# Loading the first token block of x in two column halves, with the opening transposes, warm-up matmuls and first projection wait adjusted to it

A Trainium2 kernel in raw Bass, reviewed for correctness before it was run.

## The reference

~~~python
import jax, jax.numpy as jnp
from jax import lax
import numpy as np
D_MODEL = 1024
BATCH = 1
SEQ = 256
DEPTH = 1
CHUNK = 64
ATTN_HEADS = 8
ATTN_KV_HEADS = 2
HEAD_DIM = 64
ATTN_WIDTH = ATTN_HEADS * HEAD_DIM
KV_WIDTH = ATTN_KV_HEADS * HEAD_DIM
ATTN_SCALE = HEAD_DIM ** -0.5
IDX_HEADS = 4
IDX_DIM = 64
IDX_ROPE_DIM = 32
IDX_SCALE = (IDX_HEADS ** -0.5) * (IDX_DIM ** -0.5)
IDX_TOPK_MAX = 256
QUERY_BLOCK = 128
POOL_GROUPS = 4
POOL_WINDOWS = (2, 4, 8, 16)
POOL_WIDTH = 512
POOL_GROUP_DIM = POOL_WIDTH // POOL_GROUPS
N_EXPERTS = 32
TOP_K = 4
EXPERT_DIM = D_MODEL
SWIGLU_ALPHA = 1.702
SWIGLU_LIMIT = 7.0
EXPERT_BLOCK = 256
ROPE_THETA = 10000.0
NORM_EPS = 1e-6
IN_SPLITS = (ATTN_WIDTH, KV_WIDTH, KV_WIDTH, IDX_HEADS * IDX_DIM, IDX_DIM, IDX_HEADS, POOL_WIDTH, D_MODEL, D_MODEL)
IN_WIDTH = ATTN_WIDTH + 2 * KV_WIDTH + IDX_HEADS * IDX_DIM + IDX_DIM + IDX_HEADS + POOL_WIDTH + 2 * D_MODEL
kernel_name = "hybrid_dsa_pool_moe_block"
def rms_norm(x, g):
    xf = x.astype(jnp.float32)
    y = xf * lax.rsqrt(jnp.mean(xf * xf, axis=-1, keepdims=True) + NORM_EPS)
    return (y * g.astype(jnp.float32)).astype(x.dtype)
def layer_norm(x, g, b):
    xf = x.astype(jnp.float32)
    mu = jnp.mean(xf, axis=-1, keepdims=True)
    var = jnp.mean(jnp.square(xf - mu), axis=-1, keepdims=True)
    y = (xf - mu) * lax.rsqrt(var + NORM_EPS)
    return (y * g.astype(jnp.float32) + b.astype(jnp.float32)).astype(x.dtype)
def rope(x, positions):
    d = x.shape[-1]
    inv_freq = ROPE_THETA ** (-jnp.arange(0, d, 2, dtype=jnp.float32) / d)
    ang = positions.astype(jnp.float32)[:, :, None, None] * inv_freq
    cos, sin = jnp.cos(ang), jnp.sin(ang)
    xf = x.astype(jnp.float32)
    x1, x2 = xf[..., : d // 2], xf[..., d // 2:]
    return jnp.concatenate([x1 * cos - x2 * sin, x2 * cos + x1 * sin], axis=-1).astype(x.dtype)
def dsa_attention(q, k, v, q_idx, k_idx, w_idx):
    b, s = q.shape[0], q.shape[1]
    n_sel = min(IDX_TOPK_MAX, s // 4)
    n_blocks = s // QUERY_BLOCK
    groups = ATTN_HEADS // ATTN_KV_HEADS
    key_pos = jnp.arange(s, dtype=jnp.int32)
    k_idx_f = k_idx.astype(jnp.float32)
    def to_blocks(a):
        return jnp.moveaxis(a.reshape((b, n_blocks, QUERY_BLOCK) + a.shape[2:]), 1, 0)
    q_b = to_blocks(q.reshape(b, s, ATTN_KV_HEADS, groups, HEAD_DIM))
    qi_b = to_blocks(q_idx)
    w_b = to_blocks(w_idx)
    starts = jnp.arange(n_blocks, dtype=jnp.int32) * QUERY_BLOCK
    def block_fn(args):
        qb, qib, wb, t0 = args
        t = t0 + jnp.arange(QUERY_BLOCK, dtype=jnp.int32)
        chunk_end = (t // CHUNK + 1) * CHUNK
        logits = jnp.einsum('bthd,bsd->bths', qib.astype(jnp.float32), k_idx_f)
        score = jnp.einsum('bths,bth->bts', jax.nn.relu(logits), wb.astype(jnp.float32)) * IDX_SCALE
        admissible = key_pos[None, :] < chunk_end[:, None]
        score = jnp.where(admissible[None], score, -jnp.inf)
        _, sel = lax.top_k(score, n_sel)
        valid = sel < chunk_end[None, :, None]
        k_sel = jax.vmap(lambda kk, ii: kk[ii])(k, sel)
        v_sel = jax.vmap(lambda vv, ii: vv[ii])(v, sel)
        att = jnp.einsum('btrgd,btnrd->btrgn', qb.astype(jnp.float32), k_sel.astype(jnp.float32)) * ATTN_SCALE
        att = jnp.where(valid[:, :, None, None, :], att, -jnp.inf)
        prob = jax.nn.softmax(att, axis=-1)
        return jnp.einsum('btrgn,btnrd->btrgd', prob.astype(v.dtype), v_sel)
    out = lax.map(block_fn, (q_b, qi_b, w_b, starts))
    return jnp.moveaxis(out, 0, 1).reshape(b, s, ATTN_WIDTH)
def multiscale_pool(p, pool_mix_w, pool_scale):
    b, s, _ = p.shape
    pf = p.astype(jnp.float32).reshape(b, s, POOL_GROUPS, POOL_GROUP_DIM)
    csum = jnp.concatenate([jnp.zeros_like(pf[:, :1]), jnp.cumsum(pf, axis=1)], axis=1)
    t = jnp.arange(s, dtype=jnp.int32)
    means = []
    for g, w in enumerate(POOL_WINDOWS):
        lo = jnp.maximum(t + 1 - w, 0)
        cnt = jnp.minimum(t + 1, w).astype(jnp.float32)
        means.append((csum[:, 1:, g] - csum[:, lo, g]) / cnt[None, :, None])
    mean = jnp.stack(means, axis=2)
    mixed = (mean - pf).astype(p.dtype)
    mixed = jnp.einsum('bsgc,gcd->bsgd', mixed, pool_mix_w)
    return mixed.reshape(b, s, POOL_WIDTH) * pool_scale
def moe_ffn(h, router_w, router_b, w_gate_up, b_gate_up, w_down, b_down):
    b, s, d = h.shape
    n_tok = b * s
    hf = h.reshape(n_tok, d)
    logits = (hf @ router_w + router_b).astype(jnp.float32)
    top_vals, top_idx = lax.top_k(logits, TOP_K)
    gates = jax.nn.softmax(top_vals, axis=-1)
    n_assign = n_tok * TOP_K
    expert_flat = top_idx.reshape(-1)
    token_flat = jnp.arange(n_assign, dtype=jnp.int32) // TOP_K
    gate_flat = gates.reshape(-1)
    order = jnp.argsort(expert_flat)
    e_sorted = expert_flat[order]
    counts = jnp.bincount(expert_flat, length=N_EXPERTS)
    group_start = jnp.cumsum(counts) - counts
    padded = (counts + EXPERT_BLOCK - 1) // EXPERT_BLOCK * EXPERT_BLOCK
    pad_end = jnp.cumsum(padded)
    pad_start = pad_end - padded
    dest = pad_start[e_sorted] + (jnp.arange(n_assign, dtype=jnp.int32) - group_start[e_sorted])
    n_blocks = -(-(n_assign + N_EXPERTS * (EXPERT_BLOCK - 1)) // EXPERT_BLOCK)
    n_rows = n_blocks * EXPERT_BLOCK
    slot_token = jnp.full((n_rows,), n_tok, jnp.int32).at[dest].set(token_flat[order])
    slot_gate = jnp.zeros((n_rows,), jnp.float32).at[dest].set(gate_flat[order])
    block_expert = jnp.minimum(
        jnp.searchsorted(pad_end, jnp.arange(n_blocks, dtype=jnp.int32) * EXPERT_BLOCK, side='right'),
        N_EXPERTS - 1)
    h_pad = jnp.concatenate([hf, jnp.zeros((1, d), hf.dtype)], axis=0)
    def run_block(args):
        tok, e = args
        xb = h_pad[tok]
        gu = xb @ w_gate_up[e] + b_gate_up[e]
        gate = jnp.minimum(gu[:, :EXPERT_DIM], SWIGLU_LIMIT)
        up = jnp.clip(gu[:, EXPERT_DIM:], -SWIGLU_LIMIT, SWIGLU_LIMIT)
        act = gate * jax.nn.sigmoid(SWIGLU_ALPHA * gate) * (up + 1.0)
        return act @ w_down[e] + b_down[e]
    out = lax.map(run_block, (slot_token.reshape(n_blocks, EXPERT_BLOCK), block_expert))
    out = out.reshape(n_rows, d) * slot_gate[:, None].astype(out.dtype)
    y = jax.ops.segment_sum(out, slot_token, num_segments=n_tok + 1)[:n_tok]
    return y.reshape(b, s, d)
def setup_inputs(seed: int = 0) -> dict:
    key = jax.random.key(seed)
    ks = jax.random.split(key, 24)
    L = DEPTH
    def normal(k, shape, scale):
        return jax.random.normal(k, shape, jnp.float32) * scale
    x = normal(ks[0], (BATCH, SEQ, D_MODEL), 1.0)
    offsets = jax.random.randint(ks[1], (BATCH, 1), 0, 16, dtype=jnp.int32) * CHUNK
    positions = jnp.arange(SEQ, dtype=jnp.int32)[None, :] + offsets
    return {
        "x": x,
        "positions": positions,
        "norm1_g": 1.0 + normal(ks[2], (L, D_MODEL), 0.05),
        "w_in": normal(ks[3], (L, D_MODEL, IN_WIDTH), D_MODEL ** -0.5),
        "q_norm_g": 1.0 + normal(ks[4], (L, HEAD_DIM), 0.05),
        "k_norm_g": 1.0 + normal(ks[5], (L, HEAD_DIM), 0.05),
        "idx_k_norm_g": 1.0 + normal(ks[6], (L, IDX_DIM), 0.05),
        "idx_k_norm_b": normal(ks[7], (L, IDX_DIM), 0.05),
        "w_branch_attn": normal(ks[8], (L, ATTN_WIDTH, D_MODEL), ATTN_WIDTH ** -0.5),
        "pool_mix_w": normal(ks[9], (L, POOL_GROUPS, POOL_GROUP_DIM, POOL_GROUP_DIM), POOL_GROUP_DIM ** -0.5),
        "pool_scale": 1.0 + normal(ks[10], (L, POOL_WIDTH), 0.05),
        "w_branch_pool": normal(ks[11], (L, POOL_WIDTH, D_MODEL), POOL_WIDTH ** -0.5),
        "w_out": normal(ks[12], (L, D_MODEL, D_MODEL), D_MODEL ** -0.5),
        "norm2_g": 1.0 + normal(ks[13], (L, D_MODEL), 0.05),
        "router_w": normal(ks[14], (L, D_MODEL, N_EXPERTS), D_MODEL ** -0.5),
        "router_b": normal(ks[15], (L, N_EXPERTS), 0.01),
        "w_gate_up": normal(ks[16], (L, N_EXPERTS, D_MODEL, 2 * EXPERT_DIM), D_MODEL ** -0.5),
        "b_gate_up": normal(ks[17], (L, N_EXPERTS, 2 * EXPERT_DIM), 0.02),
        "w_down": normal(ks[18], (L, N_EXPERTS, EXPERT_DIM, D_MODEL), EXPERT_DIM ** -0.5),
        "b_down": normal(ks[19], (L, N_EXPERTS, D_MODEL), 0.02),
    }
def reference(x, positions, norm1_g, w_in, q_norm_g, k_norm_g, idx_k_norm_g, idx_k_norm_b,
              w_branch_attn, pool_mix_w, pool_scale, w_branch_pool, w_out, norm2_g,
              router_w, router_b, w_gate_up, b_gate_up, w_down, b_down):
    b, s, _ = x.shape
    split_at = np.cumsum(IN_SPLITS)[:-1].tolist()
    for l in range(DEPTH):
        h = rms_norm(x, norm1_g[l])
        proj = h @ w_in[l]
        q, k, v, qi, ki, wi, pool_in, gate_a, gate_p = jnp.split(proj, split_at, axis=-1)
        q = rope(rms_norm(q.reshape(b, s, ATTN_HEADS, HEAD_DIM), q_norm_g[l]), positions)
        k = rope(rms_norm(k.reshape(b, s, ATTN_KV_HEADS, HEAD_DIM), k_norm_g[l]), positions)
        v = v.reshape(b, s, ATTN_KV_HEADS, HEAD_DIM)
        qi = qi.reshape(b, s, IDX_HEADS, IDX_DIM)
        qi = jnp.concatenate([rope(qi[..., :IDX_ROPE_DIM], positions), qi[..., IDX_ROPE_DIM:]], axis=-1)
        ki = layer_norm(ki, idx_k_norm_g[l], idx_k_norm_b[l])[:, :, None, :]
        ki = jnp.concatenate([rope(ki[..., :IDX_ROPE_DIM], positions), ki[..., IDX_ROPE_DIM:]], axis=-1)[:, :, 0]
        attn = dsa_attention(q, k, v, qi, ki, wi)
        pooled = multiscale_pool(pool_in, pool_mix_w[l], pool_scale[l])
        merged = (jax.nn.sigmoid(gate_a) * (attn @ w_branch_attn[l])
                  + jax.nn.sigmoid(gate_p) * (pooled @ w_branch_pool[l]))
        x = x + merged @ w_out[l]
        h2 = rms_norm(x, norm2_g[l])
        x = x + moe_ffn(h2, router_w[l], router_b[l], w_gate_up[l], b_gate_up[l], w_down[l], b_down[l])
    return x
_drawn_inputs = setup_inputs
def setup_inputs(seed=0):
    import zlib
    import numpy as np
    out = dict(_drawn_inputs(seed))
    spreads = {}
    factors = {'q_norm_g': 2.762, 'b_gate_up': 5.549, 'b_down': 6.459}
    for name, (base, spread) in spreads.items():
        noise = np.random.default_rng([zlib.crc32(name.encode()), seed]).standard_normal(out[name].shape)
        drawn = base * np.exp(spread * noise) if base else spread * noise
        out[name] = __import__('jax').numpy.asarray(drawn.astype(out[name].dtype))
    for name, factor in factors.items():
        out[name] = (out[name] * factor).astype(out[name].dtype)
    return out
~~~

## The kernel before

This version passed the check below.

Parts that the change does not touch are left out, as marked.

~~~python
import concourse.bass as bass
from concourse import mybir
from contextlib import ExitStack
P = 128
SEQ = 256
D = 1024
NB = SEQ // P
KC = D // P
HEADS, KV, HD = 8, 2, 64
IH, ID, IROPE = 4, 64, 32
CHUNK = 64
N_SEL = 64
GROUPS, PW = 4, 512
WINDOWS = (2, 4, 8, 16)
E, TOPK = 32, 4
T = 64
PAIRS = E // 2
BANK = 512
C_Q, C_K, C_QI, C_KI, C_POOL, C_GA, C_GP = 0, 512, 768, 1024, 1092, 1604, 2628
IN_W = 3652
EPS = 1e-6
SCALE = HD ** -0.5
IDX_SCALE = (IH ** -0.5) * (ID ** -0.5)
ALPHA, LIMIT = 1.702, 7.0
K_IDENT, K_TRI, K_ONES, K_IOTA, K_INVF = 0, 128, 256, 384, 448
K_W = 480
R_QG, R_KG, R_IG, R_IB, R_RB = 0, 64, 128, 192, 256
R_W = 288
P_G1, P_PS, P_G2 = 0, 8, 12
P_W = 20
GU_SLOTS, DN_SLOTS = 8, 2
SLOTS = GU_SLOTS + DN_SLOTS
HALVES = 12
PRE_UNITS = 24
EARLY = 5
UW = 4096
HW = 2048
NEG_MASK = -3.0e38
REPL = -3.4e38
PAD = -3.39e38
BIG_RANK = 1.0e6
TWO_PI = 6.283185307179586
MAGIC = 12582912.0
# ... lines 44 to 49 left out
def block_kernel(nc, x_d, pos_d, w_in, w_a, w_b, w_out, mix_d, router_d, w_gu, w_dn, b_dn,
                 consts_d, bands_d, rows_d, cols_d, bgu_d, out_d):
    f32, i32 = mybir.dt.float32, mybir.dt.int32
    ALU = mybir.AluOpType
    ACT = mybir.ActivationFunctionType
    AX = mybir.AxisListType.X
    ctx = ExitStack()
    with ctx:
        def sb(name, width, dt=f32, parts=P):
            return ctx.enter_context(nc.sbuf_tensor(name, [parts, width], dt))
        def sem(name):
            return ctx.enter_context(nc.semaphore(name))
# ... lines 62 to 118 left out
        PT = [ptb[:, 0:1024].rearrange("p (k h q) -> p k h q", k=1, h=HEADS),
# ... lines 120 to 135 left out
        bank = [ctx.enter_context(nc.psum_tensor(f"bank{j}", [P, BANK], f32)) for j in range(8)]
        PAIR_BANKS = [(0, 1), (2, 3), (4, 5)]
        TB = [bank[6], bank[7]]
        SUM = [[bank[4], bank[0]], [bank[5], bank[1]]]
        GB, DB, TU, XY, SB = bank[0:2], bank[2], [bank[3], bank[6]], bank[4:6], bank[7]
# ... lines 141 to 145 left out
        dn_used = [sem(f"dn_used{j}") for j in range(DN_SLOTS)]
        bgu_in, g2_in, turned_ready, turned_read = sem("bgu_in"), sem("g2_in"), sem("turned_ready"), sem("turned_read")
        x_in = [sem("x_in0"), sem("x_in1")]
        filled = sem("filled")
        ident_in, cols_in, small_in, late_in = sem("ident_in"), sem("cols_in"), sem("small_in"), sem("late_in")
        rw_in, bd_in = sem("rw_in"), sem("bd_in")
        dve_step = sem("dve_step")
        xn_ready = sem("xn_ready")
        t_ready = sem("t_ready")
        t_read = [sem("t_read0"), sem("t_read1")]
        job_ready, job_read = sem("job_ready"), sem("job_read")
        ms_ready, root_ready = sem("ms_ready"), sem("root_ready")
        trig_arg, trig_ready = sem("trig_arg"), sem("trig_ready")
        roped = sem("roped")
        relu_ready, relu_used = sem("relu_ready"), sem("relu_used")
        mixedT_ready = sem("mixedT_ready")
        att_masked, att_exp, prob_ready = sem("att_masked"), sem("att_exp"), sem("prob_ready")
        merged_ready, x2_ready = sem("merged_ready"), sem("x2_ready")
        lg_ready, ex_ready, gates_ready = sem("lg_ready"), sem("ex_ready"), sem("gates_ready")
        n_ready = sem("n_ready")
        chosen_ready = sem("chosen_ready")
        gatesT_ready, gatesT_read = sem("gatesT_ready"), sem("gatesT_read")
        out_done = sem("out_done")
        count_ready, count_read = sem("count_ready"), sem("count_read")
        sel_ready, selg_ready, rank_down = sem("sel_ready"), sem("selg_ready"), sem("rank_down")
        gu_done = [gu_used[3], gu_used[7]]
        gu_copied = [sem(f"gu_copied{h}") for h in range(2)]
        clipped = sem("clipped")
        last_in = [sem(f"last_in{r}") for r in range(3)]
        first_used, first_in = sem("first_used"), sem("first_in")
        last_copied, sum_done, out_ready = sem("last_copied"), sem("sum_done"), [sem(f"out_ready{h}") for h in range(2)]
        sig_ready, act_ready = sem("sig_ready"), sem("act_ready")
        up_ready, prod_ready = sem("up_ready"), sem("prod_ready")
        d_done, d_copied = dn_used[1], sem("d_copied")
        JOBS = ["T0", "T1", "S", "X0", "X1", "Y0", "Y1", "Y2", "Y3"]
        done = {j: sem(f"{j}_done") for j in JOBS}
        read = {j: sem(f"{j}_read") for j in JOBS}
        groups = [(C_K, 290), (C_K + 290, 290), (C_Q, 512), (C_POOL, 512),
                  (C_GA, 512), (C_GA + 512, 512), (C_GP, 512), (C_GP + 512, 512)]
        def pre_unit_src(u):
            if u < 16:
                c0, n = groups[u // 2]
                k0 = 4 * (u % 2)
                return w_in[k0 * P:(k0 + 4) * P, c0:c0 + n].rearrange("(k p) n -> p k n", p=P), n * 4
            w, r0 = [(w_b, 16), (w_a, 18), (w_out, 20)][0 if u < 18 else 1 if u < 20 else 2]
            r = (u - r0) * 2 * P
            return w[r:r + 2 * P, :].rearrange("(k p) n -> p k n", p=P), 2 * D
        def gu_src(e, i):
            return w_gu[bass.ds(e * D + i * 2 * P, 2 * P), :].rearrange("(p k) n -> p (k n)", k=2)
        def dn_src(e, j):
            return w_dn[bass.ds(e * D + j * 4 * P, 4 * P), :].rearrange("(p k) n -> p (k n)", k=4)
        (TJ_X, TJ_K, TJ_QI, TJ_KI, TJ_L0, TJ_L1, TJ_Q, TJ_MIX, TJ_POOL, TJ_S0, TJ_S1,
         TJ_P0, TJ_P1, TJ_O, TJ_M, TJ_H2, TJ_R, TJ_RANK) = (
            0, 4, 5, 6, 7, 9, 11, 19, 23, 13, 15, 21, 25, 29, 31, ((35, 36), (38, 40)), (37, 41), (39, 42))
        BJ_WB, BJ_WA, BJ_WO = 8, 10, 12
        def short_read(eng, n):
            eng.wait_ge(t_read[0], (n + 1) // 2)
            eng.wait_ge(t_read[1], n // 2)
        LAST_OF_BRANCH = {17: 2 * (BJ_WB + NB), 19: 2 * (BJ_WA + NB), 23: 2 * (BJ_WO + NB)}
        block = ctx.enter_context(nc.Block())
        @block.sync
        def _(sp):
            sp.dma_start(x[:, 0, :], x_d[0:P, :]).then_inc(x_in[0], 16)
            def unit_free(u):
                if u < 16 and u % 2 == 1:
                    sp.wait_ge(job_ready, u + 1)
                elif u in LAST_OF_BRANCH:
                    sp.wait_ge(job_ready, LAST_OF_BRANCH[u])
                else:
                    sp.wait_ge(unit_used[u % HALVES], u // HALVES + 1 if u % 2 == 0 else 1)
            def pre_unit(u):
                s = u % HALVES
                if u >= HALVES:
                    unit_free(u - HALVES)
                src, w = pre_unit_src(u)
                k = 4 if u < 16 else 2
                sp.dma_start(v3(half[s][:, 0:w], k), src).then_inc(unit_in[s], 16)
            def load_gu(i, e):
                sp.dma_start(gu_slot[i][:, :], gu_src(e, i % 4)).then_inc(gu_in[i], 16)
            def load_dn(j, e):
                sp.dma_start(dn_slot[j][:, :], dn_src(e, j)).then_inc(dn_in[j], 16)
            def halves_used(s):
                for u in (2 * s, 2 * s + 1):
                    unit_free(HALVES + u)
            pre_unit(0)
            sp.dma_start(x[:, 1, :], x_d[P:2 * P, :]).then_inc(x_in[1], 16)
            for u in range(1, PRE_UNITS):
                pre_unit(u)
            for j in range(DN_SLOTS):
                sp.sem_inc(dn_in[j], 16)
            for s in range(2):
                halves_used(s)
                load_gu(s, 0)
            sp.wait_ge(t_ready, TJ_O + 2)
            load_gu(2, 0)
            load_gu(3, 0)
            halves_used(2)
            load_gu(4, 1)
            sp.wait_ge(job_ready, 2 * (BJ_WB + NB))
            load_gu(5, 1)
            halves_used(3)
            load_gu(6, 1)
            sp.wait_ge(job_ready, 2 * (BJ_WA + NB))
            load_gu(7, 1)
            for j in range(DN_SLOTS):
                halves_used(4 + j)
                load_dn(j, 0)
            def gates_a(expert, used, first=0, end=4):
                for i in range(first, end):
                    sp.wait_ge(gu_used[i], used)
                    load_gu(i, expert)
            def gates_b(expert, used, first=0, end=4):
                for i in range(first, end):
                    sp.wait_ge(gu_used[4 + i], used)
                    load_gu(4 + i, expert + 1)
            def downs_a(expert, used):
                for j in range(DN_SLOTS):
                    sp.wait_ge(dn_used[j], used)
                    load_dn(j, expert)
            def downs_b(expert, used):
                for j in range(DN_SLOTS):
                    sp.wait_ge(dn_used[j], used)
                    load_dn(j, expert + 1)
            sp.wait_ge(first_used, 1)
            sp.dma_start(gu_slot[0][:, 0:HW], gu_src(2, 0)[:, 0:HW]).then_inc(first_in, 16)
            sp.wait_ge(gu_used[0], 1)
            sp.dma_start(gu_slot[0][:, HW:UW], gu_src(2, 0)[:, HW:UW]).then_inc(gu_in[0], 16)
            gates_a(2, 1, 1, 4)
            gates_b(2, 1)
            downs_b(0, 2)
            for p in range(2, EARLY):
                ahead = EARLY - p
                gates_a(2 * p, p, 0, ahead)
                downs_a(2 * p - 2, 2 * p - 1)
                gates_a(2 * p, p, ahead, 4)
                gates_b(2 * p, p, 0, ahead)
                downs_b(2 * p - 2, 2 * p)
                gates_b(2 * p, p, ahead, 4)
            sp.wait_ge(n_ready, 1)
            n = sp.value_load(n_t[0:1, 0:1], min_val=PAIRS, max_val=4 * PAIRS)
            downs_a(2 * EARLY - 2, 2 * EARLY - 1)
            with sp.Fori(EARLY - 1, n - 1) as it:
                here, q, q2, q3 = sp.snap(2 * ((it + 1) % PAIRS)), sp.snap(it + 1), sp.snap(2 * it + 2), sp.snap(2 * it + 3)
                gates_a(here, q)
                downs_b(sp.snap(2 * (it % PAIRS)), q2)
                gates_b(here, q)
                downs_a(here, q3)
            last = sp.snap(n + 0)
            sp.wait_ge(gu_used[0], last)
            sp.dma_start(gu_slot[0][:, :], dn_src(E - 1, 0)).then_inc(last_in[0], 16)
            sp.wait_ge(gu_used[1], last)
            for r in range(2):
                sp.dma_start(gu_slot[1][:, HW * r:HW * r + HW], dn_src(E - 1, 1)[:, HW * r:HW * r + HW]).then_inc(last_in[1 + r], 16)
            for b in range(NB):
                for h in range(2):
                    sp.wait_ge(out_ready[h], b + 1)
                    sp.dma_start(out_d[b * P:(b + 1) * P, 512 * h:512 * h + 512], x[:, b, 512 * h:512 * h + 512]).then_inc(out_done, 16)
            sp.wait_ge(out_done, 64)
        @block.gpsimd
        def _(pool_e):
            pool_e.wait_ge(unit_in[0], 16)
            pool_e.dma_start(consts[:, P:K_W], consts_d[:, P:K_W]).then_inc(small_in, 16)
            pool_e.dma_start(rows[:, :], rows_d.to_broadcast([P, R_W])).then_inc(small_in, 16)
            pool_e.dma_start(posi[:, :], pos_d).then_inc(small_in, 16)
            pool_e.wait_ge(unit_in[2], 16)
            pool_e.dma_start(bands_t, bands_d).then_inc(late_in, 16)
            pool_e.dma_start(mixw, mix_d.rearrange("g c d -> c g d")).then_inc(late_in, 16)
            pool_e.dma_start(bgu_t[:, :], bgu_d).then_inc(bgu_in, 16)
            for k in range(2):
                for m in range(2):
                    pool_e.dma_start(g2_t[64 * m:64 * m + 64, k:KC:2],
                                     cols_d[k:P:2, P_G2 + m:P_G2 + KC:2], allow_slow_non_contiguous=True).then_inc(g2_in, 16)
            pool_e.wait_ge(t_ready, TJ_M + 4)
            for h in range(2):
                pool_e.dma_start(bd_sb[E * h:E * h + E, :], b_dn[:, 512 * h:512 * h + 512]).then_inc(bd_in, 16)
            pool_e.wait_ge(merged_ready, NB)
            pool_e.dma_start(rw, router_d.rearrange("(k p) e -> p k e", p=P)).then_inc(rw_in, 16)
        @block.scalar
        def _(act):
            def root(col, n, which):
                act.wait_ge(ms_ready, which)
                nc.scalar.activation(small[:, col:col + n], small[:, col:col + n], ACT.Sqrt).then_inc(root_ready, 1)
            act.dma_start(ident, consts_d[:, 0:P]).then_inc(ident_in, 16)
            act.dma_start(cols[:, :], cols_d).then_inc(cols_in, 16)
            for s in (*gu_copied, act_ready, d_copied, d_copied, read["T0"], read["T1"], read["S"]):
                act.sem_inc(s, 1)
            for b in range(NB):
                act.wait_ge(x_in[b], 16)
                nc.scalar.activation(xn[:, b, :], x[:, b, :], ACT.Square, accum_out=small[:, 128 + b:129 + b]).then_inc(xn_ready, 1)
            root(128, 2, 1)
            act.wait_ge(trig_arg, 2)
            nc.scalar.activation(sin_t, angs[1], ACT.Sin).then_inc(trig_ready, 1)
            nc.scalar.activation(cos_t, angs[3], ACT.Sin).then_inc(trig_ready, 1)
            act.wait_ge(root_ready, 2)
            def job(j, dst):
                for b in range(NB):
                    act.wait_ge(job_ready, 2 * j + b + 1)
                    n = groups[j][1]
                    src = bank[PAIR_BANKS[j % 3][b]][:, 0:n]
                    nc.scalar.activation(dst[:, b, :], src, ACT.Copy, scale=small[:, 128 + b:129 + b]).then_inc(job_read, 1)
            def gate_job(j, dst, half):
                for b in range(NB):
                    act.wait_ge(job_ready, 2 * j + b + 1)
                    src = bank[PAIR_BANKS[j % 3][b]][:, :]
                    nc.scalar.activation(dst[:, b, half * 512:half * 512 + 512], src, ACT.Sigmoid,
                                         scale=small[:, 128 + b:129 + b]).then_inc(job_read, 1)
            def tcopy(j, dst, n=BANK, func=ACT.Copy):
                act.wait_ge(t_ready, j + 1)
                src = TB[j % 2][:, 0:n]
                if len(dst.shape) == 3:
                    src = v3(src, dst.shape[1])
                if len(dst.shape) == 4:
                    src = v4(src, dst.shape[1], dst.shape[2])
                nc.scalar.activation(dst, src, func).then_inc(t_read[j % 2], 1)
            job(0, kvx[:, :, 0:290])
            job(1, kvx[:, :, 290:580])
            root(132, 6, 2)
            job(2, qq)
            root(140, 16, 3)
            job(3, pool)
            tcopy(TJ_K, kT.rearrange("p k (b t) -> p b k t", b=NB))
            tcopy(TJ_QI, qiT.rearrange("p k (b t) -> p b k t", b=NB))
            tcopy(TJ_KI, kiT_t[:, :], SEQ)
            for par in range(2):
                tcopy(TJ_L0 + par, relu[:, par::2, 0:P], 2 * P, ACT.Relu)
            act.wait_ge(relu_used, 1)
            for par in range(2):
                tcopy(TJ_L1 + par, relu[:, par::2, :], BANK, ACT.Relu)
            gate_job(4, siga, 0)
            for b in range(NB):
                tcopy(TJ_Q + b, qT[:, :, b * P:b * P + P])
            gate_job(5, siga, 1)
            for b in range(NB):
                act.wait_ge(att_masked, b + 1)
                for h in range(HEADS):
                    nc.scalar.activation(att[b][:, h, :], att[b][:, h, :], ACT.Exp,
                                         bias=small[:, 156 + 8 * b + h:157 + 8 * b + h],
                                         accum_out=small[:, 172 + 8 * b + h:173 + 8 * b + h]).then_inc(att_exp, 1)
                if b == 0:
                    for j in range(2):
                        tcopy(TJ_MIX + j, mixedT[:, 2 * j:2 * j + 2, :])
            gate_job(6, sigp, 0)
            tcopy(TJ_P0, PT[0][:, 0, 0:4, :])
            tcopy(TJ_P1, PT[1][:, 0, 0:4, :])
            tcopy(TJ_P1 + 2, PT[1][:, 1, 0:4, :])
            gate_job(7, sigp, 1)
            for b in range(NB):
                tcopy(TJ_O + b, attnT[:, :, b * P:b * P + P])
            for j in (0, 2):
                tcopy(TJ_M + j, hT[:, 0:4, (j // 2) * P:(j // 2) * P + P])
            for b in range(NB):
                act.wait_ge(x2_ready, 2 * b + 2)
                nc.scalar.activation(xn[:, b, :], x[:, b, :], ACT.Square, accum_out=small[:, 128 + b:129 + b]).then_inc(xn_ready, 1)
                root(128 + b, 1, 4 + b)
                act.wait_ge(root_ready, 10 + 2 * b - 2)
                act.wait_ge(xn_ready, NB + 2 * b + 1)
                nc.scalar.activation(xn[:, b, :], x[:, b, :], ACT.Copy, scale=small[:, 128 + b:129 + b]).then_inc(xn_ready, 1)
            for b in range(NB):
                act.wait_ge(lg_ready, b + 1)
                nc.scalar.activation(rr[:, 128 + 32 * b:160 + 32 * b], rr[:, 40 * b:40 * b + E], ACT.Exp,
                                     bias=small[:, 190 + b:191 + b]).then_inc(ex_ready, 1)
            act.wait_ge(gatesT_ready, 1)
            nc.scalar.activation(gatesT, SB[0:2 * E, 0:SEQ], ACT.Copy).then_inc(gatesT_read, 1)
            def copy_gu(e, through, acted):
                act.wait_ge(gu_done[e], through)
                act.wait_ge(act_ready, acted)
                nc.scalar.activation(gu_sb[:, 0:512], GB[0][:, :], ACT.Copy).then_inc(gu_copied[0], 1)
            def sigmoid(count):
                act.wait_ge(clipped, count)
                nc.scalar.activation(sg, gu1[:, :, 0, :], ACT.Sigmoid, scale=ALPHA).then_inc(sig_ready, 1)
            def copy_d(e, count):
                act.wait_ge(d_done, count)
                nc.scalar.activation(dsb[:, 512 * e:512 * e + 512], DB[:, :], ACT.Copy).then_inc(d_copied, 1)
            def pair(q, q1, q2, q3, last):
                act.wait_ge(done["S"], q)
                nc.scalar.activation(selgT, SB[:, :], ACT.Copy).then_inc(read["S"], 1)
                copy_gu(1, q, q2)
# ... lines 423 to 430 left out
            pair(1, 2, 2, 3, False)
            act.wait_ge(n_ready, 1)
            n = act.value_load(n_t[0:1, 0:1], min_val=PAIRS, max_val=4 * PAIRS)
            with act.Fori(1, n - 1) as it:
                pair(act.snap(it + 1), act.snap(it + 2), act.snap(2 * it + 2), act.snap(2 * it + 3), False)
            pair(n, None, act.snap(2 * n), act.snap(2 * n + 1), True)
            act.wait_ge(d_done, act.snap(2 * n + 1))
            nc.scalar.activation(dsb[:, 512:1024], DB[:, :], ACT.Copy).then_inc(last_copied, 1)
            for b in range(NB):
                act.wait_ge(sum_done, 2 * b + 1)
                nc.scalar.activation(x[:, b, 0:512], SUM[b][0][:, :], ACT.Copy).then_inc(out_ready[0], 1)
        @block.vector
        def _(dve):
# ... lines 444 to 449 left out
            V = nc.vector
# ... lines 451 to 462 left out
            for j in range(4):
                gained(TJ_X + j, 4 * (j % 2), j // 2, P_G1)
            dve.wait_ge(xn_ready, NB)
            root_and_reciprocal(128, 2, 1.0 / D, 1)
# ... lines 467 to 539 left out
            for b in range(NB):
                nk = P * (b + 1)
                short_read(dve, (TJ_L0, TJ_L1)[b] + 2)
                step(V.tensor_scalar(score[:, b, 0:nk], relu[:, 0, 0:nk], wi3[:, b, 0:1], None, ALU.mult))
                for h in range(1, IH):
# ... lines 545 to 558 left out
            for b in range(NB):
                nk = P * (b + 1)
                per = BANK // nk
                first = TJ_S0 if b == 0 else TJ_S1
                if b == 1:
                    dve.wait_ge(t_ready, TJ_X + 4)
                for j in range(HEADS // per):
                    dve.wait_ge(t_ready, first + j + 1)
                    h0 = 4 * (j // 2) + j % 2 if b == 1 else j
                    V.scalar_tensor_tensor(out=att[b][:, h0:h0 + 2 * per - 1:2, :], in0=v3(TB[(first + j) % 2][:, :], per),
                                           scalar=SCALE, in1=pen[:, b, 0:nk].unsqueeze(1).to_broadcast([P, per, nk]),
                                           op0=ALU.mult, op1=ALU.add).then_inc(t_read[(first + j) % 2], 1)
                short_read(dve, first + HEADS // per)
                mx = small[:, 156 + 8 * b:164 + 8 * b]
                step(V.tensor_reduce(out=mx, in_=att[b], op=ALU.max, axis=AX))
# ... lines 574 to 764 left out
        def _(pe):
            MM = nc.tensor.matmul
            for j in range(DN_SLOTS):
                pe.sem_inc(dn_used[j], 1)
            for j in range(4):
                pe.sem_inc(done[f"Y{j}"], 2)
            tj = [0]
            def t_job(j):
                assert j == tj[0], (j, tj[0])
                tj[0] += 1
                if j >= 2:
                    pe.wait_ge(t_read[j % 2], j // 2)
                return TB[j % 2]
            def transposes(j, srcs):
                dst = t_job(j)
                for k, s in enumerate(srcs):
                    ins = nc.tensor.transpose(dst[:, k * P:k * P + P], s, ident)
                ins.then_inc(t_ready, 1)
            def unit(u):
                s = u % HALVES
                pe.wait_ge(unit_in[s], 16 * (u // HALVES + 1))
                return half[s]
            def free_unit(u, ins):
                ins.then_inc(unit_used[u % HALVES], 1)
            def free_banks(j):
                if j >= 3:
                    pe.wait_ge(job_read, 2 * (j - 2))
            def projection(j, between=None, under={}):
                free_banks(j)
                n = groups[j][1]
                for half in range(2):
                    u = 2 * j + half
                    w = v3(unit(u)[:, 0:4 * n], 4)
                    for b in range(NB):
                        for k in range(4):
                            kc = 4 * half + k
                            for call in under.get(8 * half + 4 * b + k, ()):
                                call()
                            ins = MM(bank[PAIR_BANKS[j % 3][b]][:, 0:n], hT[:, kc, b * P:b * P + P], w[:, k, :],
                                     start=kc == 0, stop=kc == KC - 1)
                            if between is not None and (half, b, k) == (0, 0, 1):
                                between()
                        if between is not None and (half, b) == (0, 0):
                            short_read(pe, TJ_X + 4)
                        if half == 0 and b == 1:
                            free_unit(u, ins)
                        if half == 1:
                            ins.then_inc(job_ready, 1)
            def branch(b, j0, u0, nk, lhs, between=()):
                j = j0 + b
                free_banks(j)
                for k in range(nk):
                    for at, call in between:
                        if k == at:
                            call()
                    u = u0 + k // 2
                    w = v3(unit(u)[:, :], 2)
                    for h in range(2):
                        ins = MM(bank[PAIR_BANKS[j % 3][h]][:, :], lhs[:, k, b * P:b * P + P], w[:, k % 2, 512 * h:512 * h + 512],
                                 start=k == 0, stop=k == nk - 1)
                        if k == nk - 1:
                            ins.then_inc(job_ready, 1)
                    if b == NB - 1 and k % 2 == 1 and k < nk - 1:
                        free_unit(u, ins)
            pe.wait_ge(filled, 1)
            for _ in range(5):
                MM(bank[5][:, 0:256], selg1[:, 0:P], selg1[:, :], start=True, stop=True)
            pe.wait_ge(ident_in, 16)
            def turn_x(b):
                pe.wait_ge(x_in[b], 16)
                for g in range(2):
                    transposes(TJ_X + 2 * b + g, [x[:, b, (4 * g + k) * P:(4 * g + k + 1) * P] for k in range(4)])
            def turn_biases():
                pe.wait_ge(bgu_in, 16)
                for k in range(4):
                    for g in range(4):
                        ins = MM(DB[32 * g:32 * g + 32, k * P:k * P + P], ident[:, k::4],
                                 bgu_t[:, :].rearrange("p (e j c g) -> p e j c g", e=E, j=2, c=4)[:, :, :, g, :],
                                 start=True, stop=True)
                ins.then_inc(turned_ready, 1)
            turn_x(0)
            short_read(pe, TJ_X + 2)
            projection(0, lambda: turn_x(1))
            for j in range(1, 4):
                projection(j)
            def turn_k():
                pe.wait_ge(roped, 1)
                transposes(TJ_K, [kdup[:, b, kv, :] for b in range(NB) for kv in range(KV)])
            def turn_qi():
                pe.wait_ge(roped, 3)
                transposes(TJ_QI, [kvqi[:, b, 256 + P * g:256 + P * g + P] for b in range(NB) for g in range(2)])
            def turn_ki():
                transposes(TJ_KI, [kidup[:, b, :] for b in range(NB)])
            def index_scores(b):
                short_read(pe, TJ_KI + 1)
                nk = P * (b + 1)
                j = (TJ_L0, TJ_L1)[b]
                dst = [t_job(j + par) for par in range(2)]
                for i in range(2):
                    for par in range(2):
                        r = 64 * par
                        ins = MM(dst[par][:, i * nk:i * nk + nk], qiT[r:r + 64, i, b * P:b * P + P], kiT_t[r:r + 64, 0:nk],
                                 start=True, stop=True)
                        if i == 1:
                            ins.then_inc(t_ready, 1)
            def turn_q(b):
                pe.wait_ge(roped, 4)
                transposes(TJ_Q + b, [qq[:, b, P * g:P * g + P] for g in range(4)])
            def scores(b, pair):
                short_read(pe, TJ_Q + 2)
                nk = P * (b + 1)
                per = BANK // nk
                j = (TJ_S0, TJ_S1)[b] + 2 * pair
                dst = [t_job(j + par) for par in range(2)]
                for i in range(per):
                    for par in range(2):
                        h = 4 * pair + par + 2 * i
                        r = 64 * par
                        ins = MM(dst[par][:, i * nk:i * nk + nk], qT[r:r + 64, h // 2, b * P:b * P + P], kT[r:r + 64, h // 4, 0:nk],
                                 start=True, stop=True)
                        if i == per - 1:
                            ins.then_inc(t_ready, 1)
            def turn_probs(b, kb, g):
                pe.wait_ge(prob_ready, b + 1)
                transposes((TJ_P0, TJ_P1)[b] + 2 * kb + g,
                           [att[b][:, 4 * g + i, kb * P:kb * P + P] for i in range(4)])
            def mix(j):
                pe.wait_ge(late_in, 32)
                pe.wait_ge(job_read, 8)
                dst = t_job(TJ_MIX + j)
                for i in range(2):
                    g = 2 * j + i
                    MM(dst[:, i * SEQ:i * SEQ + P], pool[:, 0, g * P:g * P + P], bands[:, g, 0, :], start=True, stop=True)
                    MM(dst[:, i * SEQ + P:(i + 1) * SEQ], pool[:, 0, g * P:g * P + P], bands[:, g, 1, :], start=True, stop=False)
                    ins = MM(dst[:, i * SEQ + P:(i + 1) * SEQ], pool[:, 1, g * P:g * P + P], bands[:, g, 2, :], start=False, stop=True)
                ins.then_inc(t_ready, 1)
            def pooled(j):
                short_read(pe, TJ_MIX + 2)
                dst = t_job(TJ_POOL + j)
                for i in range(2):
                    g = 2 * j + i
                    ins = MM(dst[:, i * SEQ:(i + 1) * SEQ], mixw[:, g, :], mixedT[:, g, :], start=True, stop=True)
                ins.then_inc(t_ready, 1)
            def attended(b):
                short_read(pe, TJ_P1 + 4)
                dst = t_job(TJ_O + b)
                for kv in range(KV):
# ... lines 912 to 923 left out
            projection(7, under={1: [lambda: turn_probs(0, 0, 0)], 3: [lambda: turn_probs(0, 0, 1)],
                                 5: [lambda: pooled(0)], 7: [lambda: pooled(1)],
                                 9: [lambda: turn_probs(1, 0, 0)], 11: [lambda: turn_probs(1, 0, 1)],
                                 13: [lambda: turn_probs(1, 1, 0)], 15: [lambda: turn_probs(1, 1, 1)]})
            short_read(pe, TJ_POOL + 2)
            branch(0, BJ_WB, 16, 4, pooledT, ((2, lambda: attended(0)), (3, lambda: attended(1))))
            branch(1, BJ_WB, 16, 4, pooledT)
            short_read(pe, TJ_O + 2)
            branch(0, BJ_WA, 18, 4, attnT)
            def turn_merged(b):
# ... lines 934 to 940 left out
            branch(1, BJ_WA, 18, 4, attnT, ((2, lambda: turn_merged(0)),))
            short_read(pe, TJ_M + 2)
            msk = v3(rr[:, 640:704], NB)
            def router(b, halves):
                pe.wait_ge(rw_in, 16)
                j = TJ_R[b]
                for g in halves:
                    if g == 0:
                        pe.wait_ge(t_read[j % 2], j // 2)
                    else:
                        t_job(j)
                    pe.wait_ge(t_read[TJ_H2[b][g] % 2], TJ_H2[b][g] // 2 + 1)
# ... lines 953 to 956 left out
            def ranks(b):
                pe.wait_ge(chosen_ready, b + 1)
                dst = t_job(TJ_RANK[b])
                if b == 0:
                    MM(dst[:, 0:E], tri, msk[:, b, :], start=True, stop=True)
                    MM(dst[:, P:P + E], ones, msk[:, b, :], start=True, stop=True).then_inc(t_ready, 1)
                else:
                    MM(dst[:, 0:E], tri, msk[:, b, :], start=True, stop=True).then_inc(t_ready, 1)
                    MM(TU[0][:, 0:E], ones, msk[:, b, :], start=True, stop=True).then_inc(count_ready, 1)
# ... lines 966 to 979 left out
            branch(0, BJ_WO, 20, 8, hT, ((4, lambda: turn_merged(1)),))
            short_read(pe, TJ_M + 4)
            free_banks(BJ_WO + 1)
            for h in range(2):
# ... lines 984 to 1022 left out
            def scatter(e, b, freed, with_bias=False):
                for h in range(2):
                    pe.wait_ge(read[f"Y{h}"] if b == 1 else read[f"X{h}"] if e == 0 else read[f"Y{2 + h}"], freed)
                    if with_bias:
                        MM(XY[h][:, :], gatesT[E * h:E * h + E, b * P:b * P + P], bd_sb[E * h:E * h + E, :], start=True, stop=False)
# ... lines 1028 to 1030 left out
            def scatter_a(b, q1, q3, q4, with_bias):
                if b == 0:
                    pe.wait_ge(d_copied, q3)
                    pe.wait_ge(read["S"], q1)
                    if with_bias:
                        pe.wait_ge(gatesT_read, 1)
                        pe.wait_ge(bd_in, 32)
                scatter(0, b, q1 if b == 0 else q4, with_bias)
            def scatter_b(b, q, q2, q3):
                if b == 0:
                    pe.wait_ge(d_copied, q2)
                    pe.wait_ge(read["S"], q)
                scatter(1, b, q2 if b == 0 else q3)
            def gates_by_slot(count, count2):
                pe.wait_ge(selg_ready, count2)
# ... lines 1046 to 1115 left out
            def pair(count, turn_no, first, last):
# ... lines 1117 to 1123 left out
                if last:
                    between.append((6, lambda: x_in_sums(q3)))
                else:
                    between.append((6, lambda: gather(count(turn_no + 2), q3)))
                gate_up(1, in1, q2, None, between)
# ... lines 1129 to 1133 left out
                if last:
                    add_to_sums(0, 1, q1, q3)
                    last_down(q3)
                    add_to_sums(0, 0, q1, q3)
                else:
                    down(1, 0, dn_b, q3, q3)
                    turn(q4, q3)
                    down(1, 1, dn_b, q3, q3)
            gather_rest()
            gate_up(0, 16, 1, 1, [(3, gates_turned), (5, turn_biases)], whole_first=True)
            short_read(pe, TJ_RANK[1] + 1)
            pe.wait_ge(count_read, 1)
            turn(2, 1)
# ... lines 1147 to 1173 left out
def kernel(**inputs):
# ... lines 1175 to 1194 left out
    args = [nc.dram_tensor(k, v.shape, mb.dt.from_np(v.dtype), kind="ExternalInput").ap() for k, v in arrays.items()]
    out = nc.dram_tensor("out_dram", (SEQ, D), mb.dt.float32, kind="ExternalOutput").ap()
# ... lines 1197 to 1200 left out
~~~

## The change

The change shortens the start of the kernel. The first 128 rows of x arrive as two 512-column DMAs, so TensorE can transpose the first four 128-column chunks while the second half is still on its way. One warm-up matmul is dropped because the data comes sooner. The first projection now waits only for the transposed chunks that its first matmuls read.

~~~diff
--- before.py
+++ after.py
@@ -204,9 +204,10 @@
         LAST_OF_BRANCH = {17: 2 * (BJ_WB + NB), 19: 2 * (BJ_WA + NB), 23: 2 * (BJ_WO + NB)}
         block = ctx.enter_context(nc.Block())
         @block.sync
         def _(sp):
-            sp.dma_start(x[:, 0, :], x_d[0:P, :]).then_inc(x_in[0], 16)
+            for h in range(2):
+                sp.dma_start(x[:, 0, 512 * h:512 * h + 512], x_d[0:P, 512 * h:512 * h + 512]).then_inc(x_in[0], 16)
             def unit_free(u):
                 if u < 16 and u % 2 == 1:
                     sp.wait_ge(job_ready, u + 1)
                 elif u in LAST_OF_BRANCH:
@@ -329,9 +330,9 @@
             act.dma_start(cols[:, :], cols_d).then_inc(cols_in, 16)
             for s in (*gu_copied, act_ready, d_copied, d_copied, read["T0"], read["T1"], read["S"]):
                 act.sem_inc(s, 1)
             for b in range(NB):
-                act.wait_ge(x_in[b], 16)
+                act.wait_ge(x_in[b], (32, 16)[b])
                 nc.scalar.activation(xn[:, b, :], x[:, b, :], ACT.Square, accum_out=small[:, 128 + b:129 + b]).then_inc(xn_ready, 1)
             root(128, 2, 1)
             act.wait_ge(trig_arg, 2)
             nc.scalar.activation(sin_t, angs[1], ACT.Sin).then_inc(trig_ready, 1)
@@ -826,14 +827,14 @@
                             ins.then_inc(job_ready, 1)
                     if b == NB - 1 and k % 2 == 1 and k < nk - 1:
                         free_unit(u, ins)
             pe.wait_ge(filled, 1)
-            for _ in range(5):
+            for _ in range(4):
                 MM(bank[5][:, 0:256], selg1[:, 0:P], selg1[:, :], start=True, stop=True)
             pe.wait_ge(ident_in, 16)
             def turn_x(b):
-                pe.wait_ge(x_in[b], 16)
                 for g in range(2):
+                    pe.wait_ge(x_in[b], 16 * g + 16 if b == 0 else 16)
                     transposes(TJ_X + 2 * b + g, [x[:, b, (4 * g + k) * P:(4 * g + k + 1) * P] for k in range(4)])
             def turn_biases():
                 pe.wait_ge(bgu_in, 16)
                 for k in range(4):
@@ -842,9 +843,9 @@
                                  bgu_t[:, :].rearrange("p (e j c g) -> p e j c g", e=E, j=2, c=4)[:, :, :, g, :],
                                  start=True, stop=True)
                 ins.then_inc(turned_ready, 1)
             turn_x(0)
-            short_read(pe, TJ_X + 2)
+            short_read(pe, TJ_X + 1)
             projection(0, lambda: turn_x(1))
             for j in range(1, 4):
                 projection(j)
             def turn_k():
~~~

## The check

The check is the build for the chip, then a run in the instruction-level simulator with its race detector on. The run must end, and the outputs must be finite and agree with the reference within bounds. The ways it can end:

A. it passes
B. a data race: two accesses to the same memory (SBUF, PSUM or DRAM) that nothing orders, a PSUM bank conflict among them
C. a semaphore race: a wait that different increments can meet, or an increment or clear that is not ordered with a wait and can change what the wait sees
D. deadlock or hang: instructions wait on each other for ever, whether the build finds the cycle, the simulator stops, or the run times out
E. NaN or inf turns up in an output or on the way
F. wrong values: finite, but they differ from the reference by more than the check allows
G. a read of memory that was never written or still holds another tile's data, or an access out of bounds
H. the build refuses the kernel: no space, an operand or instruction that the hardware rules do not allow, or a check of the builder such as low-precision accumulation
I. the chip stops the program with an error

## The review, before the run

**x_in[0], the place that deserves the least trust.** The SP queue now issues two DMAs back to back. They write `x[:, 0, 0:512]` and `x[:, 0, 512:1024]`, and both end in `.then_inc(x_in[0], 16)`. Nothing separates them: SP does not wait between the two, so both are in flight together.

There are two consumers:
- ScalarE waits for `(32, 16)[b]`, which is 32 for block 0. That is the sum of all increments, so it can be met only when both halves have landed. Safe.
- TensorE waits for `16 * g + 16`, which is 16 for g=0 and 32 for g=1. The 32 is safe. The 16 is a partial count of a semaphore that two unordered producers raise.

A DMA's 16 is made of up to 16 separate engine completions. The Trainium skill's page "DMA: Bandwidth & Descriptors" says that completion is not FIFO per issuing engine. It also says that two in-flight DMAs on one semaphore can satisfy a wait early, and it asks for one semaphore per in-flight transfer.

With numbers: 15 engines finish half 0, and one of them also finishes its share of half 1. The count is then 16 while one engine's eight partitions of `x[:, 0, 0:512]` are still unwritten. The g=0 transposes would then read missing data. Even if simulated timing delivers half 0 first, the wait can be met by different increments, and that is what a semaphore check reports.

The visible code avoids this pattern elsewhere:
- `first_in` is kept apart from `gu_in[0]` for the two halves of `gu_slot[0]`.
- `last_in` has three semaphores, two of them for the halves of `gu_slot[1]`.
- `late_in` and `bd_in`, each shared by two DMAs, are waited for at their full 32 in the lines shown.
- `unit_in[s]` is reused, but `pre_unit` calls `unit_free(u - HALVES)` first, which orders the second load behind use of the first.

**Relaxed projection wait.** `short_read(pe, TJ_X + 1)` gives `t_read[0] >= 1` and `t_read[1] >= 0`. The first matmuls (half 0, b=0, k=0..3) read `hT[:, 0:4, 0:128]`, which comes only from `gained(TJ_X + 0, ...)`. Then `short_read(pe, TJ_X + 4)` requires 2 and 2 before b=1 or the second half. Safe.

**turn_x(1) inside the projection.** It runs after k=1. `t_job(2)` needs `t_read[0] >= 1` and `t_job(3)` needs `t_read[1] >= 1`. DVE reaches both from jobs 0 and 1, which were already issued, so there is no cycle. Its wait on `x_in[1]` stays at 16 with a single DMA. Safe.

**Expression precedence.** `16 * g + 16 if b == 0 else 16` groups as intended.

**PSUM.** Warm-ups write bank 5, transposes use banks 6 and 7, and projection 0 uses banks 0 and 1. DVE can now read bank 7 while TensorE writes bank 0, which are different banks. One warm-up fewer changes no count, since those matmuls signal nothing. Safe.

**Shapes and coverage.** The two slices tile all 1024 columns on both sides, as float32 with 128 partitions. g=0 reads columns 0 to 511 and g=1 reads 512 to 1023, which matches the halves. A wait for 0 is trivial. No build limit is in sight.

**Deadlock.** Both increments always arrive, so 32 is reached. No wait was raised beyond its supply.

**Numerics.** No arithmetic changes if the data is present. A stale read would bring NaN, but the semaphore check should speak before that.

**Remaining doubt.** A detector that took same-queue DMAs as completing in order would let this pass. One that checked only memory would call it a data race on x.

A 0.18, B 0.06, C 0.71, D 0.01, E 0.01, F 0.01, G 0.01, H 0.01, I 0.00

Forecast: C

## The result

The version failed with a semaphore race.

~~~text
SemaphoreRace: PE (I-1266) waits for semaphore $148 x_in0 >= 16, which can be met by SP (I-52) (incremented it to 16) and also by SP (I-53) (incremented it to 32): on hardware the wait may pass after either.
~~~

## The repair

A later version passed the same check. Against the failing version:

~~~diff
--- before.py
+++ after.py
@@ -139,19 +139,19 @@
         SUM = [[bank[4], bank[0]], [bank[5], bank[1]]]
         GB, DB, TU, XY, SB = bank[0:2], bank[2], [bank[3], bank[6]], bank[4:6], bank[7]
         unit_in = [sem(f"unit_in{s}") for s in range(HALVES)]
         unit_used = [sem(f"unit_used{s}") for s in range(HALVES)]
         gu_in = [sem(f"gu_in{s}") for s in range(GU_SLOTS)]
         gu_used = [sem(f"gu_used{s}") for s in range(GU_SLOTS)]
         dn_in = [sem(f"dn_in{j}") for j in range(DN_SLOTS)]
         dn_used = [sem(f"dn_used{j}") for j in range(DN_SLOTS)]
         bgu_in, g2_in, turned_ready, turned_read = sem("bgu_in"), sem("g2_in"), sem("turned_ready"), sem("turned_read")
-        x_in = [sem("x_in0"), sem("x_in1")]
+        x_in, x_rest = [sem("x_in0"), sem("x_in1")], sem("x_rest")
         filled = sem("filled")
         ident_in, cols_in, small_in, late_in = sem("ident_in"), sem("cols_in"), sem("small_in"), sem("late_in")
         rw_in, bd_in = sem("rw_in"), sem("bd_in")
         dve_step = sem("dve_step")
         xn_ready = sem("xn_ready")
         t_ready = sem("t_ready")
         t_read = [sem("t_read0"), sem("t_read1")]
         job_ready, job_read = sem("job_ready"), sem("job_read")
         ms_ready, root_ready = sem("ms_ready"), sem("root_ready")
@@ -200,19 +200,19 @@
         BJ_WB, BJ_WA, BJ_WO = 8, 10, 12
         def short_read(eng, n):
             eng.wait_ge(t_read[0], (n + 1) // 2)
             eng.wait_ge(t_read[1], n // 2)
         LAST_OF_BRANCH = {17: 2 * (BJ_WB + NB), 19: 2 * (BJ_WA + NB), 23: 2 * (BJ_WO + NB)}
         block = ctx.enter_context(nc.Block())
         @block.sync
         def _(sp):
             for h in range(2):
-                sp.dma_start(x[:, 0, 512 * h:512 * h + 512], x_d[0:P, 512 * h:512 * h + 512]).then_inc(x_in[0], 16)
+                sp.dma_start(x[:, 0, 512 * h:512 * h + 512], x_d[0:P, 512 * h:512 * h + 512]).then_inc((x_in[0], x_rest)[h], 16)
             def unit_free(u):
                 if u < 16 and u % 2 == 1:
                     sp.wait_ge(job_ready, u + 1)
                 elif u in LAST_OF_BRANCH:
                     sp.wait_ge(job_ready, LAST_OF_BRANCH[u])
                 else:
                     sp.wait_ge(unit_used[u % HALVES], u // HALVES + 1 if u % 2 == 0 else 1)
             def pre_unit(u):
                 s = u % HALVES
@@ -325,19 +325,21 @@
         def _(act):
             def root(col, n, which):
                 act.wait_ge(ms_ready, which)
                 nc.scalar.activation(small[:, col:col + n], small[:, col:col + n], ACT.Sqrt).then_inc(root_ready, 1)
             act.dma_start(ident, consts_d[:, 0:P]).then_inc(ident_in, 16)
             act.dma_start(cols[:, :], cols_d).then_inc(cols_in, 16)
             for s in (*gu_copied, act_ready, d_copied, d_copied, read["T0"], read["T1"], read["S"]):
                 act.sem_inc(s, 1)
             for b in range(NB):
-                act.wait_ge(x_in[b], (32, 16)[b])
+                act.wait_ge(x_in[b], 16)
+                if b == 0:
+                    act.wait_ge(x_rest, 16)
                 nc.scalar.activation(xn[:, b, :], x[:, b, :], ACT.Square, accum_out=small[:, 128 + b:129 + b]).then_inc(xn_ready, 1)
             root(128, 2, 1)
             act.wait_ge(trig_arg, 2)
             nc.scalar.activation(sin_t, angs[1], ACT.Sin).then_inc(trig_ready, 1)
             nc.scalar.activation(cos_t, angs[3], ACT.Sin).then_inc(trig_ready, 1)
             act.wait_ge(root_ready, 2)
             def job(j, dst):
                 for b in range(NB):
                     act.wait_ge(job_ready, 2 * j + b + 1)
@@ -827,19 +829,19 @@
                             ins.then_inc(job_ready, 1)
                     if b == NB - 1 and k % 2 == 1 and k < nk - 1:
                         free_unit(u, ins)
             pe.wait_ge(filled, 1)
             for _ in range(4):
                 MM(bank[5][:, 0:256], selg1[:, 0:P], selg1[:, :], start=True, stop=True)
             pe.wait_ge(ident_in, 16)
             def turn_x(b):
                 for g in range(2):
-                    pe.wait_ge(x_in[b], 16 * g + 16 if b == 0 else 16)
+                    pe.wait_ge(x_rest if (b, g) == (0, 1) else x_in[b], 16)
                     transposes(TJ_X + 2 * b + g, [x[:, b, (4 * g + k) * P:(4 * g + k + 1) * P] for k in range(4)])
             def turn_biases():
                 pe.wait_ge(bgu_in, 16)
                 for k in range(4):
                     for g in range(4):
                         ins = MM(DB[32 * g:32 * g + 32, k * P:k * P + P], ident[:, k::4],
                                  bgu_t[:, :].rearrange("p (e j c g) -> p e j c g", e=E, j=2, c=4)[:, :, :, g, :],
                                  start=True, stop=True)
                 ins.then_inc(turned_ready, 1)
~~~

## Which parts matter

Each of these was run through the same check:

- only the part of the repair at lines 148 to 148 (from `x_in = [sem("x_in0"), sem("x_in1")]`) of the failing version: failed with a semaphore race, as before
- the repair without its part at lines 209 to 209 (from `sp.dma_start(x[:, 0, 512 * h:512 * h + 512], x_d[0:P, 512 * h:512 * h `) of the failing version: failed with a semaphore race ("SemaphoreRace: Activation (I-393) waits for semaphore $148 x_in0 >= 16, which can be met by SP (I-52) (incremented it to 16) and also by SP (I-53) (incremented it to 32): on hardware the wait may pass after either.")
- the repair without its part at lines 334 to 334 (from `act.wait_ge(x_in[b], (32, 16)[b])`) of the failing version: deadlocked ("DeadlockException: Deadlock detected! / simulate(): machine quiescent with 16 timeline(s) still parked — deadlock: /   core 0 I-1346: parked on SemWait { wait: SyncWait { sync_type: semaphore, id: 164, ant_name: Some("job_read"), wait_mode: sem_ge_imm, wait_value: Some(2), wait_reg: None }, receive_overhead_ns: 12 }")
- the repair without its part at lines 836 to 836 (from `pe.wait_ge(x_in[b], 16 * g + 16 if b == 0 else 16)`) of the failing version: deadlocked ("DeadlockException: Deadlock detected! / simulate(): machine quiescent with 22 timeline(s) still parked — deadlock: /   core 0 I-1272: parked on DeviceAcquire { device: Engine { engine: PE, component: WAIT_STAGE }, role: OTHER, parts: DeviceParts { mask: 65535, mode: 0 } }")

## Why

**The fault.** The changed load issues two DMAs that raise one semaphore:

`for h in range(2):`
`sp.dma_start(x[:, 0, 512 * h:512 * h + 512], x_d[0:P, 512 * h:512 * h + 512]).then_inc(x_in[0], 16)`

SP does not wait between them, so both are in flight together and nothing orders their completions. TensorE then waits with `pe.wait_ge(x_in[b], 16 * g + 16 if b == 0 else 16)`. For b=0, g=0 the value is 16, and that is the total from either DMA alone.

**How the message comes about.** The simulator saw I-52 bring the count to 16 and I-53 bring it to 32. I-52 and I-53 are the two SP loads. I-1266 is a PE wait on `x_in0 >= 16`, and the only such PE wait is the one for b=0, g=0. It needs `x[:, 0, 0:512]`. Because I-53's completion is ordered neither after that wait nor after the completion of I-52, its increment could equally be the one that meets it. In the simulated order the first half came first, but the checker asks what could meet the wait, not only what did.

The wait at 32, on ScalarE and for g=1 on TensorE, needs both increments, so it has only one meaning. The earlier version already used that pattern: two loads raise `late_in`, `mix` waits with `pe.wait_ge(late_in, 32)`, and that version passed.

**What removes it.** The repair gives the second half its own semaphore, `x_rest`. Four places take part:

- The declaration `x_in, x_rest = [sem("x_in0"), sem("x_in1")], sem("x_rest")`. Alone it changes nothing: that run failed as before. The repair without it was not run, but the other lines use the name.
- `.then_inc((x_in[0], x_rest)[h], 16)` is the cure. Without it both DMAs still raise `x_in0`, and the race is reported again, this time at ScalarE's new `x_in0 >= 16` wait (I-393).
- ScalarE's wait becomes 16 on `x_in[b]` plus `act.wait_ge(x_rest, 16)` for block 0. Without this part ScalarE waits for 32 on a semaphore that now reaches only 16, and the run deadlocked. In code order the stuck wait stands before ScalarE's first `job(0, ...)`, which raises `job_read`. The message names a wait for `job_read` at 2. That fits PE's `free_banks(3)`, which asks for `2 * (j - 2)`, although the message does not name the engine.
- TensorE's wait becomes `pe.wait_ge(x_rest if (b, g) == (0, 1) else x_in[b], 16)`. Without this part g=1 waits for 32 on `x_in[0]`, which never comes, and that run deadlocked too.

So one part removes the race, and the two wait parts keep the consumers in step with the new counts. This is a true cure. `x_in[0] >= 16` now means only that the first half has landed, and `x_rest >= 16` only that the second has. The early transposes keep their overlap.

**Unrelated lines.** The warm-up loop of 4 and `short_read(pe, TJ_X + 1)` stay in the passing version as they were in the failing one.

**Not settled.** The message reports the first objection only. A repair that keeps one semaphore and makes g=0 wait for 32 as well would give up the overlap; it was not run.

## On a chip

It could do harm on a chip. The Trainium skill's page "DMA: Bandwidth & Descriptors" says a DMA's 16 is counted by engines that finish independently, and that two DMAs in flight on one semaphore let a wait pass early with stale data, as observed on trn2. Here 15 completions of the first half and one of the second would let TensorE transpose part of `x[:, 0, 0:512]` before it has landed; no run shown measures this kernel on a chip.

## The review in hindsight

The review was right, in both the letter and the line. The deciding step was to separate the waits on `x_in[0]` by what can meet them: 32 "is the sum of all increments", while 16 is "a partial count of a semaphore that two unordered producers raise". Adding that SP does not wait between the two DMAs closed the case, and the 15-plus-1 count showed why the order of issue does not help.

Comparing with `first_in`, `last_in`, `late_in` and `unit_in` was also useful. It showed that in these places the kernel either splits the semaphore, waits for the full total or orders the second load.

The relaxed `short_read(pe, TJ_X + 1)` and the shorter warm-up, which it closed as safe, remain unchanged in the version that passed. The waits for 32, which it also called safe, were changed there to match the split semaphore. The memory-race alternative it left open is not what the check reported.

## What to carry to other kernels

When one load is split into several DMAs so that a consumer can start early, give each piece that is awaited separately its own semaphore. For a wait on a shared semaphore, check that it asks for the full total of every DMA that may be in flight on it, unless the later load is ordered behind the completion that the wait counts: a partial count of DMAs that nothing orders can be met by a mix of them, whatever their order of issue. When a semaphore is split, change every consumer's wait with it: a wait left at the old total hangs, as two of the partial repairs here did.
